# A change to a kernel

A Trainium2 kernel in raw Bass. Each change is traced through the code before it is run; then its result is given, and at the end why.

## The inputs

From the reference program:

~~~python
D_MODEL = 1024
BATCH = 1
SEQ = 512
DEPTH = 2
DEC_BATCH = 8
DEC_SEQ = 1
PAST_LEN = 1024
PAGE_SIZE = 128
N_A_LAYERS = DEPTH // 2
N_B_LAYERS = DEPTH - N_A_LAYERS
A_HEADS = 8
A_DK = D_MODEL // A_HEADS
A_DV = D_MODEL // A_HEADS
CONV_W = 4
CHUNK = 64
A_QKV = 2 * A_HEADS * A_DK + A_HEADS * A_DV
A_IN = A_QKV + A_HEADS * A_DV + 2 * A_HEADS
B_HEADS = 16
B_KV_HEADS = 4
B_HD = D_MODEL // B_HEADS
B_GROUP = B_HEADS // B_KV_HEADS
WINDOW = 128
BLOCK = 128
ROT_DIM = B_HD // 4
ROPE_THETA = 500000.0
D_FF = 2816
N_EXPERTS = 8
TOP_K = 2
D_FF_EXPERT = 1024
N_DENSE = (DEPTH + 1) // 2
N_MOE = DEPTH // 2
EPS = 1e-6
kernel_name = "yoco_gdn_swa_sink_moe_step"
~~~

The reference program's inputs, by name, type and shape:

~~~text
x_prompt: float32 [1, 512, 1024]
x_sample: float32 [8, 1, 1024]
state_conv: float32 [1, 8, 3, 3072]
state_delta: float32 [1, 8, 8, 128, 128]
cache_k_win: float32 [8, 128, 4, 64]
cache_v_win: float32 [8, 128, 4, 64]
a_norm: float32 [1, 1024]
a_w_in: float32 [1, 1024, 4112]
a_conv_w: float32 [1, 4, 3072]
a_A_log: float32 [1, 8]
a_dt_bias: float32 [1, 8]
a_o_norm: float32 [1, 128]
a_w_out: float32 [1, 1024, 1024]
kv_norm: float32 [1024]
w_kv: float32 [1024, 512]
k_norm: float32 [64]
b_norm: float32 [1, 1024]
b_w_q: float32 [1, 1024, 1024]
b_q_norm: float32 [1, 64]
b_sinks: float32 [1, 16]
b_w_o: float32 [1, 1024, 1024]
ffn_norm: float32 [2, 1024]
dense_w_gu: float32 [1, 1024, 5632]
dense_w_down: float32 [1, 2816, 1024]
moe_router: float32 [1, 1024, 8]
moe_router_b: float32 [1, 8]
moe_w_gu: float32 [1, 8, 1024, 2048]
moe_w_down: float32 [1, 8, 1024, 1024]
~~~

## The kernel

This version passes the check below. Parts that the changes do not touch are left out, as marked.

~~~python
from contextlib import ExitStack
import numpy as np
import concourse.bass as bass
from concourse import mybir
F32 = mybir.dt.float32
F32R = mybir.dt.float32r
I32 = mybir.dt.int32
ALU = mybir.AluOpType
ACT = mybir.ActivationFunctionType
AX = mybir.AxisListType.X
ds = bass.ds
D = 1024
KT = D // 128
TP, TS = 512, 8
NT = TP + TS
# ... lines 16 to 19 left out
NCH = TP // C
FF = 2816
NFF = FF // 128
NE, FE = 8, 1024
SLOTS = 160
BASE = 128
OVER = SLOTS - BASE
FAR = 65536
ROUNDS = -(-NT // SLOTS)
# ... lines 29 to 34 left out
WIDE = 16
CI, CONE, CU, CHALFEYE = (128 * i for i in range(4))
# ... lines 37 to 55 left out
VA, VKV, VB, VF, VO, VK, VQ = 0, 8, 16, 24, 40, 41, 42
# ... lines 57 to 64 left out
    at = i % 64
# ... lines 66 to 103 left out
    def __init__(self, eng, sem, base=0):
        self.eng, self.sem, self.base, self.k = eng, sem, base, 0
# ... lines 106 to 113 left out
def split_buffers(nc, ctx, name):
    return [ctx.enter_context(nc.sbuf_tensor(f"{name}_{part}", [128, KT, NT], F32R)) for part in ("hi", "lo")]
def placed(nc, name, shape, dt, at):
    return nc.alloc_sbuf_tensor_at(name, shape, dt, offset=at)
def shared_buffers(nc, ctx):
    c = Core()
    c.base = {}
    def sb(name, shape, dt=F32):
        c.base[name] = -(-nc.sbuf_base // 32) * 32
        return ctx.enter_context(nc.sbuf_tensor(name, shape, dt))
    c.sem = lambda name: nc.alloc_semaphore(name=name)
# ... lines 125 to 132 left out
    c.P = ctx.enter_context(nc.psum_tensor("P", [128, 8, 512], F32))
# ... lines 134 to 137 left out
def cols(c, at, n=128):
# ... lines 139 to 143 left out
def load_chunk(c, sp, number, s, src, wait=True):
# ... lines 145 to 160 left out
    for to, of in parts:
        sp.dma_start(to, of).then_inc(c.raw_loaded[s], 16)
# ... lines 163 to 171 left out
class Stream:
# ... lines 173 to 176 left out
    def piece(self, g, raw, *split):
# ... lines 178 to 180 left out
        to = lambda ap: ap.rearrange("p (k i g d) -> p k i g d", k=KT, i=2, g=2)[:, :, :, g]
# ... lines 182 to 184 left out
    def start(self, c, sp, wait=True):
# ... lines 186 to 200 left out
    def split_lo(self, nc, c, dve, i, j):
        dve.wait_ge(c.hi_done, self.number(i, j) + 1)
        for g in range(self.pieces):
            raw, hi, lo = self.piece(g, c.w_raw[:, j % 2], c.w_hi[:, j % 2], c.w_lo[:, j % 2])
            ins = nc.vector.tensor_tensor(lo, raw, hi.bitcast(F32), ALU.subtract)
        ins.then_inc(c.lo_done, 1)
# ... lines 207 to 216 left out
class Handover:
    def __init__(self, c, name, gain, x, rstd, late):
        self.gain, self.late = gain, late
# ... lines 220 to 225 left out
    def high(self, nc, c, act, k):
        nc.scalar.activation(self.x_hi[:, k], c.h[:, k], ACT.Copy, scale=self.factor(c, k)).then_inc(self.hi_ready, 1)
    def low(self, nc, c, dve, k):
        dve.wait_ge(self.hi_ready, k + 1)
        nc.vector.scalar_tensor_tensor(self.x_lo[:, k], c.h[:, k], self.factor(c, k), self.x_hi[:, k].bitcast(F32),
                                       ALU.mult, ALU.subtract).then_inc(self.lo_ready, 1)
# ... lines 232 to 262 left out
def load_phase(nc, c, io, L, st):
    xt, rows, crow, srow, junk = L.x_tokens, L.vector_rows, L.conv_rows, L.state_rows, L.square_junk
# ... lines 265 to 268 left out
    ab_cleared, L.ab_loaded = c.sem("gate_cleared"), c.sem("gate_loaded")
    ident = cols(c, CI)
    r = L.token_sums
    of_tokens = lambda t: c.P[:, 2 * t:2 * t + 2].rearrange("p b (k x) -> p (b k) x", k=KT // 2)
    with nc.Block() as block:
# ... lines 274 to 279 left out
        def _(sp):
# ... lines 281 to 287 left out
            for at, col in ((0, NQKV * 128 + D), (32, NQKV * 128 + D + AH)):
                sp.dma_start(L.ab_raw[:, :, at:at + AH], w_in[:, :, col:col + AH]).then_inc(L.ab_loaded, 16)
        @block.tensor
        def _(pe):
# ... lines 292 to 303 left out
            pe.transpose(c.P[:, 1, 0:NVEC], rows[0:NVEC, :], ident[0:NVEC, 0:NVEC]).then_inc(other, 1)
            pe.wait_ge(taken, 2)
            pe.transpose(c.P[:, 2, 0:96], crow[0:96, :], ident[0:96, 0:96]).then_inc(other, 1)
# ... lines 307 to 368 left out
def project_in_phase(nc, c, inward, st, L, ys, slot_tokens):
    sem = lambda s: c.sem(f"in_{s}")
# ... lines 371 to 378 left out
    with nc.Block() as block:
        @block.gpsimd
        def _(pool):
# ... lines 382 to 386 left out
            many = ROUNDS * NE * SLOTS * WIDE // 128
            pool.dma_start(slot_tokens.rearrange("(p a) w -> p (a w)", p=128), L.zeros[:, 0:many].bitcast(I32)).then_inc(cleared, 16)
# ... lines 389 to 412 left out
        def _(act):
# ... lines 414 to 433 left out
            nc.scalar.activation(L.ab_hi[:], L.ab_raw[:], ACT.Copy).then_inc(ab_hi_ready, 1)
# ... lines 435 to 453 left out
        def _(dve):
            dve.sem_inc(evacuated, 4)
# ... lines 456 to 481 left out
            nc.vector.tensor_tensor(L.ab_lo[:], L.ab_raw[:], L.ab_hi[:].bitcast(F32), ALU.subtract).then_inc(ab_lo_ready, 1)
# ... lines 483 to 518 left out
        ins = three_products(nc, out, w_hi[:, k], w_lo[:, k], c.x_hi[:, k], c.x_lo[:, k], k == 0, k == KT - 1)
# ... lines 520 to 522 left out
class Lane:
# ... lines 524 to 526 left out
        self.at = {who: 0 for who in steps}
# ... lines 528 to 532 left out
    def after(self, eng, i, **steps):
        if 0 <= i < NCH:
            for who, step in steps.items():
                eng.wait_ge(self.sems[who], i * len(self.steps[who]) + self.steps[who].index(step) + 1)
def delta_phase(nc, c, io, L, sp_next, early, split):
# ... lines 538 to 551 left out
    sem = lambda s: c.sem(f"delta_{s}")
# ... lines 553 to 558 left out
    L.s_stored, L.stored = s_stored, stored
    gates_pe, gates_dve = sem("gates_pe"), sem("gates_dve")
    ident, ones = cols(c, CI), cols(c, CONE)
    both = (0, 1)
    bank = lambda g, b: c.P[:, 4 * g + b].rearrange("p (h x) -> p h x", h=HL)
# ... lines 564 to 579 left out
    S = L.s_state
# ... lines 581 to 591 left out
    col = lambda i: L.s_col[:, 2 * i:2 * i + 2]
# ... lines 593 to 595 left out
    with nc.Block() as block:
# ... lines 597 to 616 left out
        def _(pool):
# ... lines 618 to 665 left out
                    chain[g].done(nc.gpsimd.tensor_tensor(big("S", g, n + 1), big("S", g, n), per_head(small("e_last", g, n)), ALU.mult),
                                  "pool", n, "S_dec")
# ... lines 668 to 674 left out
            def mask_deltas(k):
                pool.wait_ge(s_scored, 1)
                pool.wait_ge(s_scaled, 4)
                nc.gpsimd.tensor_tensor(d_mask[:, k], prod[:, k].unsqueeze(1).broadcast_to([128, TS, 128]),
                                        cols(c, CPLACE, TS).unsqueeze(2).broadcast_to([128, TS, 128]), ALU.mult).then_inc(s_masked, 1)
# ... lines 680 to 727 left out
        def _(pe):
# ... lines 729 to 736 left out
            def blocks(to, lhs, rhs):
# ... lines 738 to 774 left out
            def first(g, n):
# ... lines 776 to 987 left out
        def _(act):
# ... lines 989 to 1069 left out
            def sample_squares():
# ... lines 1071 to 1075 left out
                nc.scalar.activation(col(SO), col(SO), ACT.Sqrt, scale=1.0 / DK, bias=cols(c, CEPS, 1)).then_inc(s_rooted, 1)
# ... lines 1077 to 1130 left out
        def _(dve):
# ... lines 1132 to 1165 left out
            def first(g, n):
# ... lines 1167 to 1225 left out
            def sample_dots():
# ... lines 1227 to 1230 left out
                nc.vector.tensor_reduce(col(DOT), dots, AX, ALU.add).then_inc(s_given, 1)
            def sample_pads():
                dve.wait_ge(s_cleared, 3)
                for i, part in enumerate((1, 0)):
                    to = pads[i].rearrange("p (h b) j -> p h (b j)", b=TS)[:, :, ::TS + 1]
                    nc.vector.tensor_copy(to, tok(part)).then_inc(s_padded, 1)
            def sample_factors():
# ... lines 1238 to 1242 left out
                tt(col(C2), col(C2), col(DOT), ALU.mult).then_inc(s_scaled, 1)
            def sample_deltas():
# ... lines 1245 to 1248 left out
                tt(delta, delta, per_row(col(BETA)), ALU.mult).then_inc(s_scaled, 2)
                dve.wait_ge(s_scaled, 3)
                tt(prod, delta, per_row(col(SK)), ALU.mult).then_inc(s_scaled, 1)
# ... lines 1252 to 1255 left out
            def sample_norm():
                dve.wait_ge(s_rooted, 2)
                own_chain.link(nc.vector.reciprocal(col(SO), col(SO)))
                tt(out, out, per_row(col(SO)), ALU.mult).then_inc(s_scaled, 1)
# ... lines 1260 to 1392 left out
class Split:
    def __init__(self, c, src):
        self.src, self.hi_ready, self.low_ready = src, c.sem("split_hi_ready"), c.sem("split_low_ready")
    def high(self, nc, c, act, tiles):
        for k in tiles:
            nc.scalar.activation(c.x_hi[:, k], self.src[:, k], ACT.Copy).then_inc(self.hi_ready, 1)
    def wait_tile(self, c, pe, k):
        pe.wait_ge(self.low_ready, k + 1)
    def low(self, nc, c, dve, tiles):
        for k in tiles:
            dve.wait_ge(self.hi_ready, k + 1)
            nc.vector.tensor_tensor(c.x_lo[:, k], self.src[:, k], c.x_hi[:, k].bitcast(F32), ALU.subtract).then_inc(self.low_ready, 1)
def add_to_residual_phase(nc, c, name, st, sp_first, sp_next, split, onward, nxt):
    ready, evacuated = (c.sem(f"{name}_{s}") for s in ("ready", "evacuated"))
    with nc.Block() as block:
# ... lines 1408 to 1442 left out
        def _(dve):
            dve.sem_inc(evacuated, 4)
# ... lines 1445 to 1462 left out
def gate_up_tensor(nc, c, pe, number, at, ready, gate_read, up_read, j, norm=None):
# ... lines 1464 to 1476 left out
def dense_phase(nc, c, io, inward, st_gu, st_down, sp_next, L, onward, nxt, sems):
# ... lines 1478 to 1480 left out
    with nc.Block() as block:
# ... lines 1482 to 1498 left out
        def _(pe):
            def gu(i, first):
                for j in range(2):
                    if first and j == 1:
                        inward.sum_up(c, pe, 2)
                        pe.wait_ge(inward.mean_ready, 1)
                    gate_up_tensor(nc, c, pe, st_gu.number(i, j), i * 2 + j, ready, gate_read, up_read, j,
                                   inward if first and j == 0 else None)
# ... lines 1507 to 1521 left out
        def _(act):
# ... lines 1523 to 1525 left out
            def gu(i, first=False, last=False):
                for j in range(2):
# ... lines 1528 to 1531 left out
                    if first and j == 0:
# ... lines 1533 to 1536 left out
                    nc.scalar.activation(L.f_hi[:, i * 2 + j], L.sf[:, j], ACT.Copy).then_inc(f_hi_ready, 1)
            gu(0, first=True)
# ... lines 1539 to 1555 left out
        def _(dve):
            dve.sem_inc(gate_read, 2)
            dve.sem_inc(up_read, 2)
            dve.sem_inc(added, 2)
            for k in inward.late:
                inward.low(nc, c, dve, k)
            def gu(i, first=False, last=False):
                for j in range(2):
                    if last and j == 1:
                        st_down.split_lo(nc, c, dve, 0, 0)
                    else:
                        st_gu.split_lo(nc, c, dve, i, j + 1)
                    if first and j == 0:
# ... lines 1569 to 1577 left out
                    nc.vector.tensor_tensor(L.f_lo[:, i * 2 + j], L.sf[:, j], L.f_hi[:, i * 2 + j].bitcast(F32),
                                            ALU.subtract).then_inc(f_ready, 1)
            gu(0, first=True)
# ... lines 1581 to 1583 left out
            for q in range(chunks):
                if q + 1 < chunks:
                    st_down.split_lo(nc, c, dve, 0, q + 1)
                else:
                    nxt.split_lo(nc, c, dve, 0, 0)
# ... lines 1589 to 1595 left out
class ExpertChunks:
# ... lines 1597 to 1607 left out
        self.at = {what: m for m, what in enumerate(order)}
    def source(self, io, m):
# ... lines 1610 to 1612 left out
        half = slice(0, FE) if kind == "gate" else slice(FE, 2 * FE)
# ... lines 1614 to 1618 left out
    def split_hi(self, nc, act, r, m):
# ... lines 1620 to 1622 left out
        nc.scalar.activation(self.hi[m % 6], self.raw[s], ACT.Copy).then_inc(self.hi_done, 1)
    def split_lo(self, nc, dve, r, m):
        dve.wait_ge(self.hi_done, r * self.n + (m + 1))
        dve.wait_ge(self.used, r * self.n + (m + 3))
        nc.vector.tensor_tensor(self.lo[m % 6], self.raw[m % len(self.raw)], self.hi[m % 6].bitcast(F32),
                                ALU.subtract).then_inc(self.lo_done, 1)
# ... lines 1629 to 1632 left out
AHEAD = 5
def out_and_expert_phase(nc, c, io, L, st, xs, ys, slot_tokens):
    sem = lambda s: c.sem(f"moe_{s}")
    b_ready, added = sem("b_ready"), sem("added")
    (h_turned, h_copied, h_squared, gained, logits_ready, ms_ready, root_ready, rstd_ready, hs_ready, hs_stored, own, chosen_ready,
     counted, slots_ready, g_diff, g_exp, picked, indexed, index_ready, rel_ready) = (sem(s) for s in
        ("h_turned", "h_copied", "h_squared", "gained", "logits_ready", "ms_ready", "root_ready", "rstd_ready", "hs_ready",
         "hs_stored", "own", "chosen_ready", "counted", "slots_ready", "g_diff", "g_exp", "picked", "indexed", "index_ready",
         "rel_ready"))
    (round_open, passed, x_turned, x_scaled, xo_done, x_hi_done, x_lo_done, sg_done, f_done, f_turned, f_hi_done, f_lo_done,
     fo_done, y_act, y_dve, y_last, near_in, out_ready, stored) = (sem(s) for s in
# ... lines 1644 to 1649 stand in the diff
    NB = NCH + 1
    blocks = [(n, 128 if n < NCH else TS) for n in range(NB)]
    thirds = lambda ap: [ap[:, i * D:(i + 1) * D] for i in range(2)]
# ... lines 1653 to 1659 left out
    xg = [[x_hi[:, (2 * part + e) * KT * BASE:(2 * part + e + 1) * KT * BASE].rearrange("p (k s) -> p k s", k=KT) for e in range(2)]
          for part in range(2)]
    xg_hi, xg_lo = xg
    x_lo = c.x_lo[:].rearrange("p k t -> p (k t)").bitcast(F32)
    xr = [x_lo[:, e * D:(e + 1) * D] for e in range(2)]
    xr_over = [x_lo[0:OVER, (2 + e) * D:(3 + e) * D] for e in range(2)]
    x_f = c.pair[:].rearrange("p a t -> p (a t)")[:, 0:D]
    near = [x_lo[:, n * D:(n + 1) * D] for n in range(NCH)] + [x_f[0:TS]]
    far = [L.hs[0:rows, n] for n, rows in blocks]
    fo_t = c.scratch[:].rearrange("p a t -> p (a t)")[:, 0:256].rearrange("p (u s) -> p u s", u=2)
    of_k = lambda ap: ap.rearrange("p (k s) -> p k s", k=KT)
    wide = lambda bank: c.P[:, bank:bank + 2]
    flat2 = lambda ap: ap.rearrange("p (b f) -> p b f", b=2)
    gain = c.vec[:, VF + 8:VF + 8 + KT].unsqueeze(2)
    ident = cols(c, CI)
# ... lines 1675 to 1677 left out
    per_e = lambda ap: ap.unsqueeze(2).broadcast_to([128, NB, NE])
# ... lines 1679 to 1682 left out
    with nc.Block() as block:
        @block.sync
        def _(sp):
            st.rest(c, sp)
            bound = sp.alloc_register("sp_rounds")
            with sp.Fori(0, bound) as r:
                sp.sem_inc(round_open, 1)
                def store_y(e):
                    done = y_stored[e % 2] if e < NE - 1 else y_last
                    sp.wait_ge(y_act, r * NE + (e + 1))
                    sp.sem_inc(passed, 1)
                    if e < NE - 1:
                        sp.wait_ge(y_dve, r * (NE - 1) + (e + 1))
                        sp.sem_inc(passed, 1)
                    base = r * (NE * SLOTS) + e * SLOTS
                    sp.dma_start(ys[ds(base, BASE)], y_rows[e % 2][:, 0:D]).then_inc(done, 16)
                    for b in range(4):
                        sp.dma_start(ys[ds(base + BASE, OVER), b * 256:(b + 1) * 256],
                                     y_rows[e % 2][b * OVER:(b + 1) * OVER, D:D + 256]).then_inc(done, 16)
# ... lines 1702 to 1710 left out
                for done, n in ((y_stored[0], 320), (y_stored[1], 240), (y_last, 80)):
                    sp.wait_ge(done, r * n + n)
                    sp.sem_inc(passed, 1)
                load_bound(sp, bound)
            for n, rows in blocks:
                sp.wait_ge(out_ready, n + 1)
                to = io["y_prompt"][0, n * 128:(n + 1) * 128] if n < NCH else io["y_sample"].rearrange("b s d -> (b s) d")
                sp.dma_start(to, L.h_tok[0:rows, n]).then_inc(stored, 16)
            sp.wait_ge(stored, 16 * NB)
        @block.gpsimd
        def _(pool):
            pool.wait_ge(hs_stored, 16 * NB)
# ... lines 1723 to 1731 stand in the diff
                def read_table():
                    of_slot = slot_tokens[ds(r * (NE * SLOTS), NE * SLOTS)].rearrange("(e s) w -> s e w", e=NE)
                    pool.wait_ge(table_out, r * (32 * NB) + 32 * NB)
                    pool.sem_inc(passed, 1)
                    pool.dma_start(L.index[:, 2:NE], of_slot[0:BASE, 2:NE, 0], allow_slow_non_contiguous=True).then_inc(table_in, 16)
                    pool.dma_start(L.index[0:OVER, NE + 2:2 * NE], of_slot[BASE:SLOTS, 2:NE, 0], allow_slow_non_contiguous=True).then_inc(table_in, 16)
# ... lines 1738 to 1746 stand in the diff
                        pool.indirect_dma_start(out=slot_tokens[:, :],
                                                out_offset=bass.IndirectOffsetOnAxis(ap=row_of[0:rows, n:n + 1], axis=0),
# ... lines 1749 to 1758 stand in the diff
                    pool.sem_inc(passed, 1)
                for n, rows in blocks:
                    gather_y(near[n], L.lo_row, n, rows, near_in)
                pool.wait_ge(y_last, r * 80 + 80)
                pool.sem_inc(passed, 1)
                for n, rows in blocks:
                    gather_y(far[n], L.hi_row, n, rows, far_in[n])
                for n, rows in blocks:
                    pool.wait_ge(far_in[n], r * 16 + 16)
                    pool.sem_inc(passed, 1)
                pool.wait_ge(near_in, r * (16 * NB) + 16 * NB)
                pool.sem_inc(passed, 1)
                load_bound(pool, bound)
        @block.tensor
        def _(pe):
            pe.sem_inc(w.used, 8)
# ... lines 1775 to 1785 left out
            def turn_and_score(g):
# ... lines 1787 to 1789 left out
                for n, rows in blocks:
                    to = c.P[:, 4, n * 128:(n + 1) * 128] if n < NCH else c.P[0:rows, 5, 0:128]
                    ins = pe.transpose(to, c.h[:, g, n * 128:n * 128 + rows], ident)
# ... lines 1793 to 1795 left out
                for n, rows in (blocks[0], blocks[NCH], *blocks[1:NCH]):
# ... lines 1797 to 1804 left out
            pe.wait_ge(chosen_ready, 1)
            pe.matmul(c.P[:, 7, 0:NB * NE], cols(c, CU), flat(chosen), start=True, stop=False)
            pe.wait_ge(chosen_ready, 2)
# ... lines 1808 to 1830 stand in the diff
                        pe.transpose(c.P[:, bank + t // 4, t % 4 * 128:t % 4 * 128 + 128], sg[:, t * 128:(t + 1) * 128], ident)
                    for u in range(2):
                        ins = pe.transpose(c.P[:, over, 256 + u * 128:256 + (u + 1) * 128],
                                           sg[:, FE + u * 128:FE + (u + 1) * 128], ident)
                    ins.then_inc(f_turned, 1)
                def products(kind, e, p, bank, over, at, hi, lo, extra):
# ... lines 1837 to 1848 left out
                    def more(used):
                        for t in pair:
                            m = w.at[kind, e, t]
                            pe.wait_ge(w.lo_done, r * w.n + (m + 1))
                            for b in range(4):
                                ins = pe.matmul(c.P[b * OVER:(b + 1) * OVER, over, at:at + 256], extra(t),
# ... lines 1855 to 1864 left out
                        yield
                def project(kind, e, p, bank, at):
                    return products(kind, e, p, bank, 6, at, xg_hi[e % 2], xg_lo[e % 2], lambda t: L.xo[:, e % 2, t])
# ... lines 1868 to 1883 stand in the diff
                                pe.wait_ge(y_dve, r * (NE - 1) + (e - 1))
                            turn_f(e - 1, 4, 7)
                    for p in range(4):
# ... lines 1887 to 1893 left out
                    if e:
                        pe.wait_ge(f_lo_done, r * NE + e)
                        pe.wait_ge(fo_done, r * NE + e)
                        for p in range(4):
                            for _ in down(e - 1, p, 4, 7, L.f_hi, L.f_lo, fo_t):
                                if p == 0 and e < NE - 1:
                                    pe.wait_ge(xo_done, r * NE + (e + 2))
                            if e == NE - 1 and p == 1:
                                turn_f(e, 0, 6)
                pe.wait_ge(f_lo_done, r * NE + NE)
                pe.wait_ge(fo_done, r * NE + NE)
                for p in range(4):
# ... lines 1906 to 1911 stand in the diff
            nc.scalar.activation(L.table[:], cols(c, CONE, 1), ACT.Sqrt)
            def squares(g):
                act.wait_ge(h_copied, g + 1)
                for n, rows in blocks:
                    at = slice(g * 128, (g + 1) * 128)
# ... lines 1917 to 1930 left out
            for n in range(NB + 1):
                if n < NB:
                    rows = blocks[n][1]
                    nc.scalar.activation(L.hs[0:rows, n], L.h_tok[0:rows, n], ACT.Copy,
                                         scale=rstd[0:rows, n:n + 1]).then_inc(hs_ready, 1)
                if n:
                    rows = blocks[n - 1][1]
                    act.wait_ge(hs_ready, n)
                    act.dma_start(xs[(n - 1) * 128:(n - 1) * 128 + rows], L.hs[0:rows, n - 1]).then_inc(hs_stored, 16)
            act.wait_ge(g_diff, 1)
            nc.scalar.activation(g2, g2, ACT.Exp).then_inc(g_exp, 1)
            nc.scalar.activation(L.table[:], cols(c, CONE, 1), ACT.Silu)
            act.wait_ge(b_ready, KT)
# ... lines 1944 to 1958 stand in the diff
                        w.wait_used(act, r, m)
                        if e:
                            act.wait_ge(f_turned, r * NE + e)
                        nc.scalar.activation(flat2(sg[:, 0:FE]), wide(0), ACT.Silu)
                        nc.scalar.activation(sg[:, FE:FE + 256], c.P[:, 6, 0:256], ACT.Silu).then_inc(sg_done, 1)
                    if kind == "down" and q == KT - 1:
# ... lines 1965 to 1967 left out
                        if e < NE - 1:
                            nc.scalar.activation(y_rows[e % 2][:, 0:512], c.P[:, 4], ACT.Copy).then_inc(y_act, 1)
                        else:
                            nc.scalar.activation(flat2(y_rows[e % 2][:, 0:D]), wide(2), ACT.Copy)
                            nc.scalar.activation(y_rows[e % 2][:, D:D + 256], c.P[:, 6, 0:256], ACT.Copy).then_inc(y_act, 1)
                    if m + AHEAD < w.n:
                        w.split_hi(nc, act, r, m + AHEAD)
                    if (kind, q) == ("gate", 3) and e:
                        high_f(e - 1, 4, L.f_hi[:])
                    if (kind, q) == ("up", 3) and e < NE - 1:
                        high_x(e + 1)
                    if (kind, e, q) == ("down", NE - 2, 3):
                        high_f(NE - 1, 0, xg_hi[0])
                load_bound(act, bound)
        @block.vector
        def _(dve):
            chain = Chain(dve, own)
            tt = lambda to, a, b, op: chain.link(nc.vector.tensor_tensor(to, a, b, op))
            ts = lambda to, a, s0, s1, *ops: chain.link(nc.vector.tensor_scalar(to, a, s0, s1, *ops))
            stt = lambda to, a, s, b, o0, o1: chain.link(nc.vector.scalar_tensor_tensor(to, a, s, b, o0, o1))
            reduce = lambda to, a, op: chain.link(nc.vector.tensor_reduce(to, a, AX, op))
            chain.link(nc.vector.memset(L.r_sum[:], float(D)))
            chain.link(nc.vector.memset(L.r_work[:], 0.0))
            nc.vector.tensor_copy(L.token_ids[:], cols(c, CTOK, NB).unsqueeze(2).broadcast_to([128, NB, WIDE]))
            nc.vector.tensor_copy(L.token_hi[:], cols(c, CTOK, NB).unsqueeze(2).broadcast_to([128, NB, 2]))
            nc.vector.tensor_tensor(L.router[:], L.router[:], gain.broadcast_to([128, KT, NE]), ALU.mult).then_inc(gained, 1)
            def take(g):
                dve.wait_ge(h_turned, g + 1)
                at = slice(g * 128, (g + 1) * 128)
                nc.vector.tensor_copy(L.h_tok[:, 0:NCH, at], c.P[:, 4].rearrange("p (n f) -> p n f", n=NCH))
                nc.vector.tensor_copy(L.h_tok[0:TS, NCH, at], c.P[0:TS, 5, 0:128]).then_inc(h_copied, 1)
            for g in range(KT):
                if g % 2 == 0 and g < KT - 2:
                    st.split_lo(nc, c, dve, 0, g // 2 + 1)
# ... lines 2002 to 2014 left out
            for n, rows in blocks:
# ... lines 2016 to 2019 left out
            number = cols(c, CEXP, NE).unsqueeze(1).broadcast_to([128, NB, NE])
# ... lines 2021 to 2033 left out
            dve.sem_inc(chosen_ready, 1)
# ... lines 2035 to 2037 left out
            dve.sem_inc(chosen_ready, 1)
            nc.vector.tensor_tensor(g2, m2, m1, ALU.subtract).then_inc(g_diff, 1)
# ... lines 2040 to 2045 left out
            stt(slots, cand, float(SLOTS * (NE - 1)), slots, ALU.mult, ALU.add)
            stt(tmp, chosen, float(FAR), slots, ALU.mult, ALU.add)
            stt(flat(rel), flat(tmp), -float(FAR + 1), cols(c, CFIRST, NB * NE), ALU.add, ALU.subtract)
            def pick(e):
# ... lines 2050 to 2062 stand in the diff
            reduce(most, c.P[:, 6, 64:64 + NE], ALU.max)
            ts(more, most, float(SLOTS), 1.0, ALU.is_gt, ALU.add)
            for r in range(2, ROUNDS):
                if r < ROUNDS - 1:
                    stt(more, most, float(SLOTS * r), more, ALU.is_gt, ALU.add)
                else:
                    nc.vector.scalar_tensor_tensor(L.rounds[:], most, float(SLOTS * r), more, ALU.is_gt, ALU.add)\
                        .then_inc(slots_ready, 1)
# ... lines 2071 to 2083 stand in the diff
                    dve.wait_ge(f_hi_done, r * NE + (e + 1))
# ... lines 2085 to 2101 stand in the diff
                        w.wait_used(dve, r, m)
                        dve.wait_ge(sg_done, r * NE + (e + 1))
                        nc.vector.tensor_tensor(flat2(sg[:, 0:FE]), flat2(sg[:, 0:FE]), wide(2), ALU.mult)
                        nc.vector.tensor_tensor(sg[:, FE:FE + 256], sg[:, FE:FE + 256], c.P[:, 6, 256:512],
# ... lines 2106 to 2112 left out
                    if m + AHEAD < w.n:
                        w.split_lo(nc, dve, r, m + AHEAD)
                    if (kind, q) == ("gate", 4) and e:
                        low_f(e - 1, 4, 7, L.f_hi[:], L.f_lo[:], fo_t.rearrange("p u s -> p (u s)"))
                    if kind == "up" and e < NE - 1:
                        if q == 3:
                            low_x(e + 1)
                        if q == 4:
# ... lines 2121 to 2131 stand in the diff
            chain.link(nc.vector.reciprocal(g1, g1))
            tt(g2, g2, g1, ALU.mult)
            tt(one, one, per_e(g1), ALU.mult)
# ... lines 2135 to 2145 left out
            for n, rows in blocks:
# ... lines 2147 to 2150 left out
            for n, rows in blocks:
# ... lines 2152 to 2170 left out
def score(nc, c, pe, L, i):
    blk, j, _ = place_of(i)
    keys = 128 * tiles_of(i)
    to = score_bank(c, i)
    for g in range(2):
        pe.matmul(to[:, 2 * g:2 * g + 2], L.ident_r[:], L.mask_r[:, :, 256 - keys:256], start=True, stop=False)
    for t in range(2):
        for g in range(2):
            rows = slice(g * HD, g * HD + HD)
            ins = pe.matmul(to[:, 2 * g + t], L.q[rows, first_tile(i) + t, blk * 128:(blk + 1) * 128],
# ... lines 2181 to 2184 left out
        self.nc, self.c, self.L = nc, c, L
# ... lines 2186 to 2196 left out
        nc, L = self.nc, self.L
# ... lines 2198 to 2214 left out
def project_phase(nc, c, io, inward, other, st_kv, st_q, nxt, sp_next, L):
    sem = lambda s: c.sem(f"kvq_{s}")
# ... lines 2217 to 2219 left out
    L.sinks_ready, L.cache_stored, L.v_in, L.r_in = sem("sinks_ready"), sem("cache_stored"), v_in, small_in
    L.weights = Weights(nc, c, L)
    L.turned_q = turned
    L.scored, mask_ready, L.one_q, blank = sem("scored"), sem("mask_ready"), sem("one_q"), sem("blank")
# ... lines 2224 to 2233 left out
    ident = cols(c, CI)
# ... lines 2235 to 2238 left out
    with nc.Block() as block:
        @block.sync
        def _(sp):
            sp.dma_start(L.sinks[:], io["b_sinks"].broadcast_to([128, BH])).then_inc(small_in, 16)
            sp.dma_start(L.router[:], io["moe_router"][0].rearrange("(k p) e -> p k e", p=128)).then_inc(small_in, 16)
            sp.dma_start(L.r_bias[:], io["moe_router_b"].broadcast_to([128, NE])).then_inc(small_in, 16)
# ... lines 2245 to 2259 left out
        def _(pool):
# ... lines 2261 to 2268 left out
            nc.gpsimd.tensor_tensor(c.w_lo[:, 0], c.w_raw[:, 0], c.w_hi[:, 0].bitcast(F32), ALU.subtract).then_inc(c.lo_done, 1)
            attend_on_gpsimd(pool)
        @block.tensor
        def _(pe):
# ... lines 2273 to 2276 left out
            def side_work(name):
# ... lines 2278 to 2285 left out
                elif name in ("cache0", "cache1"):
                    pe.wait_ge(k_in, 16)
                    for i in range(8):
                        b, j = i // 2 + 4 * int(name[-1]), i % 2
                        ins = pe.transpose(c.P[:, 6 + i // 4, i % 4 * 128:i % 4 * 128 + 128], L.k_cache[:, b, j * 128:(j + 1) * 128], ident)
                elif name == "v":
                    pe.wait_ge(evacuated, N_KV)
                    for blk in range(NCH):
                        for j in range(2):
                            ins = pe.transpose(c.P[:, 6 + blk // 2, blk % 2 * 256 + j * 128:blk % 2 * 256 + j * 128 + 128],
                                               L.kv[:, 2 + j, blk * 128:(blk + 1) * 128], ident)
# ... lines 2297 to 2300 left out
                elif name == "k_rows":
                    pe.wait_ge(turned, 2)
                    for j in range(2):
                        pe.transpose(c.P[:, 6, j * 128:(j + 1) * 128], L.kv[:, j, TP - WIN:TP], ident)
                    for part in range(2):
                        for j in range(2):
                            ins = pe.transpose(c.P[0:TS, 7, part * 256 + j * 128:part * 256 + (j + 1) * 128], L.kv[:, 2 * part + j, TP:NT], ident)
# ... lines 2308 to 2349 left out
        def _(act):
# ... lines 2351 to 2393 left out
            nc.scalar.activation(L.mask_r[:], cols(c, CMASK, 256).unsqueeze(1).broadcast_to([128, 2, 256]), ACT.Copy).then_inc(mask_ready, 1)
# ... lines 2395 to 2417 left out
        def _(dve):
# ... lines 2419 to 2469 left out
            nc.vector.tensor_copy(L.ident_r[:], ident).then_inc(mask_ready, 1)
# ... lines 2471 to 2512 left out
            finish_q7(slice(0, TP)).then_inc(turned, 1)
            attend_on_vector(dve)
def attend_parts(nc, c, L):
    sem = lambda s: c.sem(f"attend_{s}")
# ... lines 2517 to 2525 left out
    at, blocks = place_of, tiles_of
# ... lines 2527 to 2530 left out
    ident = cols(c, CI)
# ... lines 2532 to 2536 left out
    def on_tensor(pe):
# ... lines 2538 to 2577 left out
        def one_turn():
            pe.wait_ge(one_p, 1)
            pe.transpose(a[:, 0:128], p[:, 0:128], ident)
            pe.transpose(b2[0:TS, 0:128], p[:, 136:144], ident).then_inc(one_ready, 1)
# ... lines 2582 to 2590 left out
        def one_turn_back():
            pe.wait_ge(one_picked, 1)
            pe.transpose(a[:, 0:128], p[:, 0:128], ident).then_inc(one_ready, 1)
# ... lines 2594 to 2602 left out
    def on_scalar(act):
        def take_turned(i):
# ... lines 2605 to 2607 left out
            nc.scalar.activation(L.probs_t[:, i % 2, 0], c.P[:, 4], ACT.Copy).then_inc(placed_act, 1)
        def high(u):
            act.wait_ge(valued, 2 * u + 2)
            nc.scalar.activation(c.x_hi[x_at(u)], out(u), ACT.Copy).then_inc(out_hi, 1)
# ... lines 2612 to 2615 left out
        def one_copy():
            act.wait_ge(one_ready, 2)
            nc.scalar.activation(pT[:].rearrange("p (b w) -> p b w", b=2)[:, :, 0:128].rearrange("p b (c r) -> p b c r", c=4)[:, :, :, 0:BH],
                                 a[:, 0:128].rearrange("p (c b h) -> p b c h", c=4, b=2), ACT.Copy).then_inc(one_copied, 1)
            nc.scalar.activation(new_pT[0:TS], b2[0:TS, 0:128], ACT.Copy).then_inc(one_copied, 1)
        def one_high():
            act.wait_ge(one_ready, 4)
            for g in range(2):
                nc.scalar.activation(by_tile(c.x_hi, g), of_one(g), ACT.Copy).then_inc(one_hi, 1)
# ... lines 2625 to 2636 left out
    def on_vector(dve):
# ... lines 2638 to 2647 left out
        def low(u):
            dve.wait_ge(out_hi, u + 1)
            nc.vector.tensor_tensor(c.x_lo[x_at(u)], out(u), c.x_hi[x_at(u)].bitcast(F32), ALU.subtract).then_inc(out_lo, 1)
        def one_limit():
# ... lines 2652 to 2655 left out
            nc.vector.tensor_tensor(st[:, 2:3], L.sink_rows[:], st[:, 0:1], ALU.subtract).then_inc(one_max, 1)
# ... lines 2657 to 2697 left out
def decoder_step(nc, io):
# ... lines 2699 to 2711 left out
    xs = nc.dram_tensor("token_rows", [NT, D], F32).ap()
    ys = nc.dram_tensor("expert_out", [ROUNDS * NE * SLOTS, D], F32).ap()
    slot_tokens = nc.dram_tensor("slot_tokens", [ROUNDS * NE * SLOTS, WIDE], I32).ap()
    with ExitStack() as whole:
        c = shared_buffers(nc, whole)
        before = nc.snapshot_sems()
        L = Layer()
        def alloc(ctx, tag="", **shapes):
            return [ctx.enter_context(nc.sbuf_tensor(name + tag, shape, F32R if name.endswith(("_hi", "_lo")) else F32))
                    for name, shape in shapes.items()]
        nothing = lambda sp: None
        with ExitStack() as layer_a:
# ... lines 2724 to 2728 left out
            def based(name, shape):
                c.base[name] = -(-nc.sbuf_base // 32) * 32
                return layer_a.enter_context(nc.sbuf_tensor(name, shape, F32))
# ... lines 2732 to 2817 left out
        L.router, L.r_bias = alloc(whole, router=[128, KT, NE], r_bias=[128, NE])
        cosg_at = -(-nc.sbuf_base // 32) * 32
        L.cosg, L.rotg = alloc(whole, cosg=[128, NT], rotg=[128, 128])
# ... lines 2821 to 2835 left out
        with ExitStack() as ctx:
# ... lines 2837 to 2867 left out
            L.index = ctx.enter_context(nc.sbuf_tensor("index", [128, 2 * NE], I32))
# ... lines 2869 to 2879 left out
def kernel(**inputs):
# ... lines 2881 to 2886 left out
    for name in _INS:
        a = _np.ascontiguousarray(given[name])
        arrays[f"in_{name}_dram"] = a
        io[name] = nc.dram_tensor(f"in_{name}_dram", a.shape, F32, kind="ExternalInput").ap()
    for i, (name, shape) in enumerate(_OUTS):
        io[name] = nc.dram_tensor(f"out_{i}_dram", shape, F32, kind="ExternalOutput").ap()
# ... lines 2893 to 2895 left out
~~~

## The check

Each version is built for the chip and then run in the instruction-level simulator with its race detector on. The run must end, and the outputs must be finite and agree with the reference within bounds. A version can fail by a data race, a semaphore race, a deadlock, NaN or inf, wrong values, a read of memory that it has not written, or a refusal by the build. The simulator fills memory that was never written with NaN and refuses most reads of bytes that still belong to an earlier tile.

## Change 1, to the kernel above

~~~diff
--- before.py
+++ after.py
@@ -1644,6 +1644,7 @@
         ("round_open", "passed", "x_turned", "x_scaled", "xo_done", "x_hi_done", "x_lo_done", "sg_done", "f_done", "f_turned",
          "f_hi_done", "f_lo_done", "fo_done", "y_act", "y_dve", "y_last", "near_in", "out_ready", "stored"))
     x_loaded = [sem("x_loaded0"), sem("x_loaded1")]
+    xo_loaded, xo_turned = [sem("xo_loaded0"), sem("xo_loaded1")], sem("xo_turned")
     table_out, table_in = sem("table_out"), sem("table_in")
     y_stored = [sem("y_stored0"), sem("y_stored1")]
     far_in = [sem(f"far_in{n}") for n in range(NCH + 1)]
@@ -1723,9 +1724,13 @@
             bound = pool.alloc_register("pool_rounds")
             with pool.Fori(0, bound) as r:
                 def gather_x(e):
-                    for to, at in ((xr[e % 2], L.index[:, e:e + 1]), (xr_over[e % 2], L.index[0:OVER, NE + e:NE + e + 1])):
-                        pool.indirect_dma_start(out=to, out_offset=None, in_=xs[:, :],
-                                                in_offset=bass.IndirectOffsetOnAxis(ap=at, axis=0)).then_inc(x_loaded[e % 2], 16)
+                    pool.indirect_dma_start(out=xr[e % 2], out_offset=None, in_=xs[:, :],
+                                            in_offset=bass.IndirectOffsetOnAxis(ap=L.index[:, e:e + 1], axis=0))\
+                        .then_inc(x_loaded[e % 2], 16)
+                def gather_over(e):
+                    pool.indirect_dma_start(out=xr_over[e % 2], out_offset=None, in_=xs[:, :],
+                                            in_offset=bass.IndirectOffsetOnAxis(ap=L.index[0:OVER, NE + e:NE + e + 1], axis=0))\
+                        .then_inc(xo_loaded[e % 2], 16)
                 def gather_y(to, at, n, rows, done):
                     pool.indirect_dma_start(out=to, out_offset=None, in_=ys[:, :],
                                             in_offset=bass.IndirectOffsetOnAxis(ap=at[0:rows, n:n + 1], axis=0)).then_inc(done, 16)
@@ -1738,9 +1743,12 @@
                     pool.wait_ge(table_in, r * 32 + 32)
                     pool.sem_inc(passed, 1)
                 for e in range(2):
-                    pool.wait_ge(index_ready, r * 2 + (e + 1))
+                    pool.wait_ge(index_ready, r * 4 + (2 * e + 1))
                     pool.sem_inc(passed, 1)
                     gather_x(e)
+                    pool.wait_ge(index_ready, r * 4 + (2 * e + 2))
+                    pool.sem_inc(passed, 1)
+                    gather_over(e)
                 pool.wait_ge(slots_ready, 1)
                 for row_of in (L.lo_row, L.hi_row):
                     for n, rows in blocks:
@@ -1749,10 +1757,11 @@
                                                 in_=L.token_ids[0:rows, n], in_offset=None).then_inc(table_out, 16)
                 read_table()
                 for e in range(2, NE):
-                    pool.wait_ge(x_turned, r * NE + (e - 1))
+                    pool.wait_ge(xo_turned, r * NE + (e - 1))
                     pool.sem_inc(passed, 1)
                     gather_x(e)
-                pool.wait_ge(x_turned, r * NE + NE)
+                    gather_over(e)
+                pool.wait_ge(xo_turned, r * NE + NE)
                 pool.sem_inc(passed, 1)
                 for done, n in ((y_stored[0], 320), (y_stored[1], 240)):
                     pool.wait_ge(done, r * n + n)
@@ -1808,23 +1817,27 @@
             pe.matmul(c.P[:, 7, 0:NB * NE], cols(c, CONE), flat(past), start=False, stop=True).then_inc(counted, 1)
             pe.matmul(c.P[:, 6, 64:64 + NE], cols(c, CONE), past[:, NCH], start=True, stop=False)
             pe.matmul(c.P[:, 6, 64:64 + NE], cols(c, CONE), chosen[:, NCH], start=False, stop=True).then_inc(counted, 1)
+            def index(e, bank, picks):
+                pe.wait_ge(picked, picks)
+                for first, many, col in ((0, BASE, 0), (BASE, OVER, 2)):
+                    for n, rows in blocks:
+                        ins = pe.matmul(c.P[0:many, bank, col:col + 2], L.pick_hi[0:rows, e, n, first:first + many],
+                                        L.token_hi[0:rows, n], start=(n == 0), stop=(n == NCH))
+                    ins.then_inc(indexed, 1)
+            index(0, 5, 1)
             bound = pe.alloc_register("pe_rounds")
             with pe.Fori(0, bound) as r:
-                def index(e, bank, at):
-                    pe.wait_ge(picked, r * 2 + (e + 1))
-                    for first, many, col in ((0, BASE, 2 * at), (BASE, OVER, 2 * at + 2)):
-                        for n, rows in blocks:
-                            ins = pe.matmul(c.P[0:many, bank, col:col + 2], L.pick_hi[0:rows, e % 2, n, first:first + many],
-                                            L.token_hi[0:rows, n], start=(n == 0), stop=(n == NCH))
-                    ins.then_inc(indexed, 1)
                 def turn_x(e):
-                    pe.wait_ge(x_loaded[e % 2], r * 128 + 32 * (e // 2 + 1))
+                    pe.wait_ge(x_loaded[e % 2], r * 64 + 16 * (e // 2 + 1))
                     for k in range(KT):
-                        pe.transpose(c.P[:, k // 4, k % 4 * 128:k % 4 * 128 + 128], xr[e % 2][:, k * 128:(k + 1) * 128], ident)
+                        ins = pe.transpose(c.P[:, k // 4, k % 4 * 128:k % 4 * 128 + 128], xr[e % 2][:, k * 128:(k + 1) * 128], ident)
+                        if k % 4 == 3:
+                            ins.then_inc(x_turned, 1)
+                    pe.wait_ge(xo_loaded[e % 2], r * 64 + 16 * (e // 2 + 1))
                     for k in range(KT):
                         ins = pe.transpose(c.P[:, 7, 256 + k * OVER:256 + (k + 1) * OVER],
                                            xr_over[e % 2][:, k * 128:(k + 1) * 128], ident[0:OVER, 0:OVER])
-                    ins.then_inc(x_turned, 1)
+                    ins.then_inc(xo_turned, 1)
                 def turn_f(e, bank, over):
                     pe.wait_ge(f_done, r * NE + (e + 1))
                     for t in range(FE // 128):
@@ -1868,16 +1881,20 @@
                 def down(e, p, bank, over, hi, lo, fo):
                     return products("down", e, p, bank, over, 0, hi, lo, lambda t: fo[:, t % 2, t // 2 * OVER:(t // 2 + 1) * OVER])
                 pe.wait_ge(round_open, r + 1)
-                index(0, 2, 0)
-                index(1, 3, 0)
+                index(1, 3, r * 2 + 2)
                 turn_x(0)
                 for e in range(NE):
-                    pe.wait_ge(x_lo_done, r * NE + (e + 1))
-                    pe.wait_ge(xo_done, r * NE + (e + 1))
+                    pe.wait_ge(x_lo_done, r * (NE + 1) + (e + 2 if e else 1))
+                    if e:
+                        pe.wait_ge(xo_done, r * NE + (e + 1))
                     for p in range(4):
+                        if e == 0 and p == 2:
+                            pe.wait_ge(x_lo_done, r * (NE + 1) + 2)
                         for _ in project("gate", e, p, 0, 0):
                             if p == 0 and e:
                                 pe.wait_ge(f_done, r * NE + e)
+                            if p == 0 and e == 0:
+                                pe.wait_ge(xo_done, r * NE + 1)
                         if p == 1 and e:
                             if e >= 2:
                                 pe.wait_ge(y_act, r * NE + (e - 1))
@@ -1906,6 +1923,7 @@
                     for _ in down(NE - 1, p, 2, 6, xg_hi[0], xg_lo[0], L.xo[:, 0].rearrange("p k s -> p (k s)")
                                   .rearrange("p (u s) -> p u s", u=2)):
                         pass
+                index(0, 5, r * 2 + 3)
                 load_bound(pe, bound)
         @block.scalar
         def _(act):
@@ -1944,15 +1962,19 @@
             bound = act.alloc_register("act_rounds")
             with act.Fori(0, bound) as r:
                 def high_x(e):
-                    act.wait_ge(x_scaled, r * NE + (e + 1))
+                    act.wait_ge(x_scaled, r * (NE + 1) + (e + 2))
                     nc.scalar.activation(xg_hi[e % 2], of_k(x_f), ACT.Copy).then_inc(x_hi_done, 1)
+                def high_first(at, n):
+                    act.wait_ge(x_scaled, r * (NE + 1) + n)
+                    nc.scalar.activation(xg_hi[0][:, at], of_k(x_f)[:, at], ACT.Copy).then_inc(x_hi_done, 1)
                 def high_f(e, bank, to):
                     act.wait_ge(f_turned, r * NE + (e + 1))
                     nc.scalar.activation(to.rearrange("p (b t) s -> p b (t s)", b=2), wide(bank), ACT.Copy).then_inc(f_hi_done, 1)
                 act.wait_ge(round_open, r + 1)
                 for m in range(AHEAD):
                     w.split_hi(nc, act, r, m)
-                high_x(0)
+                high_first(slice(0, 4), 1)
+                high_first(slice(4, KT), 2)
                 for m in range(w.n):
                     kind, e, q = w.order[m]
                     if (kind, q) == ("gate", KT - 1):
@@ -2050,13 +2072,18 @@
                 shape = [128, NB, SLOTS]
                 nc.vector.tensor_tensor(L.pick_hi[:, e % 2], cols(c, CIOTA, SLOTS).unsqueeze(1).broadcast_to(shape),
                                         rel[:, :, e:e + 1].broadcast_to(shape), ALU.is_equal).then_inc(picked, 1)
+            def take_index(e, bank, done):
+                dve.wait_ge(indexed, done)
+                nc.vector.tensor_copy(L.index[:, e:e + 1], c.P[:, bank, 0:1]).then_inc(index_ready, 1)
+                dve.wait_ge(indexed, done + 1)
+                nc.vector.tensor_copy(L.index[0:OVER, NE + e:NE + e + 1], c.P[0:OVER, bank, 2:3]).then_inc(index_ready, 1)
             pick(0)
-            pick(1)
             stt(kept, chosen, -float(FAR), slots, ALU.mult, ALU.add)
             reduce(lo_slot, kept, ALU.min)
             reduce(hi_slot, tmp, ALU.max)
             ts(L.lo_row[:], lo_slot, float(FAR), None, ALU.add)
             ts(L.hi_row[:], hi_slot, -float(FAR), None, ALU.add)
+            take_index(0, 5, 1)
             dve.wait_ge(counted, 2)
             most, more = m1[:, 0:1], m1[:, 1:2]
             dve.wait_ge(g_diff, 1)
@@ -2071,13 +2098,16 @@
             bound = dve.alloc_register("dve_rounds")
             with dve.Fori(0, bound) as r:
                 def low_x(e):
-                    dve.wait_ge(x_turned, r * NE + (e + 1))
+                    dve.wait_ge(x_turned, r * (2 * NE) + (2 * e + 2))
                     nc.vector.tensor_tensor(of_k(x_f), wide(0).rearrange("p b (k s) -> p (b k) s", k=4),
                                             gain.broadcast_to([128, KT, BASE]), ALU.mult).then_inc(x_scaled, 1)
+                    over_x(e)
+                def over_x(e):
+                    dve.wait_ge(xo_turned, r * NE + (e + 1))
                     nc.vector.tensor_tensor(L.xo[:, e % 2], c.P[:, 7, 256:512].rearrange("p (k s) -> p k s", k=KT),
                                             gain.broadcast_to([128, KT, OVER]), ALU.mult).then_inc(xo_done, 1)
                 def lower_x(e):
-                    dve.wait_ge(x_hi_done, r * NE + (e + 1))
+                    dve.wait_ge(x_hi_done, r * (NE + 1) + (e + 2))
                     nc.vector.tensor_tensor(xg_lo[e % 2], of_k(x_f), xg_hi[e % 2].bitcast(F32),
                                             ALU.subtract).then_inc(x_lo_done, 1)
                 def low_f(e, bank, over, hi, lo, fo):
@@ -2085,17 +2115,27 @@
                     rows = lambda ap: ap.rearrange("p (b t) s -> p b (t s)", b=2)
                     nc.vector.tensor_tensor(rows(lo), wide(bank), rows(hi.bitcast(F32)), ALU.subtract).then_inc(f_lo_done, 1)
                     nc.vector.tensor_copy(fo, c.P[:, over, 256:512]).then_inc(fo_done, 1)
-                def take_index(e, bank):
-                    dve.wait_ge(indexed, r * 2 + (e + 1))
-                    nc.vector.tensor_copy(L.index[:, e:e + 1], c.P[:, bank, 0:1])
-                    nc.vector.tensor_copy(L.index[0:OVER, NE + e:NE + e + 1], c.P[0:OVER, bank, 2:3]).then_inc(index_ready, 1)
+                def low_first(at, n):
+                    dve.wait_ge(x_turned, r * (2 * NE) + n)
+                    nc.vector.tensor_tensor(of_k(x_f)[:, at], c.P[:, n - 1].rearrange("p (k s) -> p k s", k=4),
+                                            gain[:, at].broadcast_to([128, 4, BASE]), ALU.mult).then_inc(x_scaled, 1)
+                def lower_first(at, n):
+                    dve.wait_ge(x_hi_done, r * (NE + 1) + n)
+                    nc.vector.tensor_tensor(xg_lo[0][:, at], of_k(x_f)[:, at], xg_hi[0][:, at].bitcast(F32),
+                                            ALU.subtract).then_inc(x_lo_done, 1)
                 dve.wait_ge(round_open, r + 1)
-                take_index(0, 2)
-                take_index(1, 3)
-                for m in range(AHEAD):
+                pick(1)
+                for m in range(3):
                     w.split_lo(nc, dve, r, m)
-                low_x(0)
-                lower_x(0)
+                first_half, second_half = slice(0, 4), slice(4, KT)
+                low_first(first_half, 1)
+                low_first(second_half, 2)
+                lower_first(first_half, 1)
+                over_x(0)
+                lower_first(second_half, 2)
+                for m in range(3, AHEAD):
+                    w.split_lo(nc, dve, r, m)
+                take_index(1, 3, r * 4 + 3)
                 for m in range(w.n):
                     kind, e, q = w.order[m]
                     if (kind, q) == ("up", KT - 1):
@@ -2121,11 +2161,11 @@
                             lower_x(e + 1)
                     if (kind, e, q) == ("down", NE - 2, 4):
                         low_f(NE - 1, 0, 6, xg_hi[0], xg_lo[0], L.xo[:, 0].rearrange("p k s -> p (k s)"))
-                dve.wait_ge(indexed, r * 2 + 2)
+                dve.wait_ge(indexed, r * 4 + 4)
                 nc.vector.tensor_scalar(flat(rel), flat(rel), -float(NE * SLOTS), None, ALU.add).then_inc(rel_ready, 1)
                 dve.wait_ge(rel_ready, r + 1)
                 pick(0)
-                pick(1)
+                take_index(0, 5, r * 4 + 5)
                 load_bound(dve, bound)
             dve.wait_ge(g_exp, 1)
             ts(g1, g2, 1.0, None, ALU.add)
~~~

### Trace

1. Hunks in order.
- New semaphores `xo_loaded[2]`, `xo_turned`.
- Pool: `gather_x` split into `gather_x` (128 rows, `x_loaded`) and `gather_over` (32 rows, `xo_loaded`); the `index_ready` waits use 4 per round; the `x_turned` waits become `xo_turned`.
- PE: `index(e, bank, picks)` moved out of the loop, with columns 0:2 and 2:4 of one bank and an `indexed` increment per group; `index(0, 5, 1)` before the loop, `index(1, 3, r*2+2)` in it, `index(0, 5, r*2+3)` at its end. `turn_x` signals `x_turned` per bank 0, 1 and `xo_turned` for bank 7. The e=0 gate waits in halves.
- ACT: `high_first` twice instead of `high_x(0)`; counts are 9 per round.
- DVE: `take_index` waits twice; `pick(1)` moved into the round; `low_first`, `lower_first`, `over_x` added; `split_lo` reordered; `take_index(0, 5, r*4+5)` at the round's end.

2. Do the `picked` counts fit? Before the loop `pick(0)` gives 1, and `index(0,5,1)` takes it. Round 0: `pick(1)` gives 2 and `index(1,3,2)` takes it; the tail `pick(0)` gives 3 and `index(0,5,3)` takes it. Round 1: 4, then 5. A middle round r uses 2r+2 and 2r+3. They match.

3. `indexed` and `index_ready`. Each `index` call now gives 2 to `indexed`: 1,2 before the loop, 3,4 for expert 1, 5,6 at the tail of round 0, then 7,8 and 9,10. DVE waits for 1,2, then 4r+3, 4r+4, then 4r+5, 4r+6. `index_ready` climbs the same way, and Pool waits for 4r+1 to 4r+4. The values agree. Each semaphore has one incrementing engine.

4. Can the new tail block? PE's `index(0,5,r*2+3)` waits for the tail `pick(0)`, which DVE reaches after `indexed >= r*4+4`, given by `index(1)` at the round's start. DVE then waits for PE's tail groups. No cycle. Before the loop, DVE issues `pick(0)` ahead of `take_index(0,5,1)`, so none there either.

5. Are `pick_hi` and `L.index` overwritten too early? `pick_hi[:,0]` is rewritten after DVE has taken both groups of the previous `index(0)`. `pick_hi[:,1]` is rewritten in the next round, after the wait for 4r+4. `L.index` column 0 is rewritten at the tail, after `x_turned` and `xo_turned` of expert 0 have passed through DVE, which means that both gathers have landed. `read_table` fills columns 2:NE and NE+2:2NE, disjoint from 0, 1, NE and NE+1. Both are safe.

6. Halves of expert 0. `turn_x(0)` fills bank 0 for k=0..3, increments `x_turned`, then fills bank 1. `low_first(first_half, 1)` reads `c.P[:, 0]` while PE may write bank 1: different banks. `low_first(second_half, 2)` reads bank 1 at `x_turned` 16r+2. `x_scaled` gives 9r+1, 9r+2, and then `high_x(1)` waits for 9r+3; `x_hi_done` is the same. `lower_first` gives `x_lo_done` 9r+1 and 9r+2. PE's gate starts at 9r+1 and writes banks 0 and 1, but DVE issued both `low_first` reads before the first `lower_first`, so its completion comes after those reads. At p=2 the second half is awaited. Bank 7 is read by `over_x(0)`; `xo_done` 8r+1 is waited for before the first extra product. Expert 7: `x_lo_done` 9r+9. These agree.

7. Gathers: `x_loaded[e%2]` gets 4 increments of 16 per round, 64, and PE waits for 64r+16(e//2+1). For e=6 or 7 that is 64r+64. `xo_loaded` is the same. Can expert e's increments mix with those of e-2? Pool issues e only after `xo_turned >= e-1`, so expert e-2 has landed. Closed.

8. Bank 5 at the tail: expert 6's output there is read on DVE (y_dve), and ACT's `high_f(6, 4, …)` is awaited by DVE's `low_f`. Tail `pick(0)` is behind both on DVE, so earlier readers of bank 5 are done when PE writes. Bank 3 at the head is behind `round_open`, which SP gives after `y_last`, hence after ACT's read of `wide(2)`.

9. What of the two groups inside one `index` call? PE's first group writes `c.P[0:128, 5, 0:2]`, and its fifth matmul increments `indexed`. PE then issues, with no wait, five matmuls into `c.P[0:32, 5, 2:4]`. DVE has `dve.wait_ge(indexed, done)` and then `tensor_copy(L.index[:, e:e + 1], c.P[:, bank, 0:1])`, which reads all 128 partitions of bank 5, quadrant 0 included. Only the next line waits for `done + 1`. So a DVE read of bank 5, quadrant 0, and TensorE writes to bank 5, quadrant 0, have nothing between them. Disjoint columns do not help: the Trainium skill, under PSUM bank collisions, says that a TensorE write and a VectorE read on one bank and quadrant at once raise an error, whether or not they touch the same bytes.

10. Does any other line order them? Before the loop DVE does reduces between `pick(0)` and the take, which makes an overlap less likely but orders nothing. At the round's tail DVE issues `pick(0)` and immediately waits for r*4+5. PE's first group can only start after that pick, so DVE is normally parked on the wait and is released as PE enters the second group: the overlap is practically built in. The old code put `ins.then_inc(indexed, 1)` after both groups, so its reads had no such partner. The printed code also guards this hazard elsewhere: the wait for `f_done` before gate extras enter bank 6 columns 0:256 protects a DVE read of columns 256:512, and `xo_done` guards bank 7 likewise.

11. Could the second group's start flag damage the first group's values? It clears bits and not data, and the first group has finished by then. Values would be right, so a wrong-value outcome is not the first symptom. `index(1,3,…)` has the same shape, but DVE takes it only after `x_turned` and `xo_turned` of expert 0, which PE gives after both groups.

12. Weighing: counts, buffer reuse and liveness close. The unordered pair of step 9 stands in both `index(0, 5, …)` calls, first at `index(0, 5, 1)`, and nearly overlaps in time at the tail. The forecast is a race report: a PSUM bank conflict on bank 5 between PE's matmuls for the 32 overflow slots and DVE's copy of column 0. The remaining doubt is whether the detector counts disjoint columns of a bank as a conflict.

Verdict before the run: it fails with a data race (chance of passing: 14 in 100).

### Result

The version failed with a data race.

~~~text
PsumBankConflict: PSUM bank conflict (core 0): DVE READ(P) and the earlier PE WRITE(P) both use PSUM bank 5, partitions 0-31, and nothing orders them: the earlier instruction is PE instruction #8300 and engine DVE is only synchronized with PE instructions through #8296.
Prior Instruction I-11785 :  PE Matmult out=[dt.float32@P_set+2562:[[4096, 32], [1, 2]]] in=[dt.float32r@token_hi_moe_set+6:[[10, 128], [1, 2]], dt.float32r@pick_hi_moe_set+608:[[1600, 128], [1, 32]]] start_tensor_calc=False stop_tensor_calc=False tile_size=(128, 32) tile_position=(0, 0) 
Current Instruction I-16265 : DVE TensorCopy wait:S[moe_indexed]>=1 out=[dt.int32@index_set:[[16, 128], [1, 1]]] in=[dt.float32@P_set+2560:[[4096, 128], [1, 1]]]  update:S[moe_index_ready]++1
~~~

## Trying a fix

Step 9 found this fault. DVE's copy from P+2560, bank 5 column 0, waits only for `moe_indexed` >= 1 and so knows PE through #8296; #8300 belongs to the second group, at column 2. `take_index` is to await both groups, which mends both `index(0, 5, …)` calls.

~~~diff
--- before.py
+++ after.py
@@ -2074,7 +2074,6 @@
                                         rel[:, :, e:e + 1].broadcast_to(shape), ALU.is_equal).then_inc(picked, 1)
             def take_index(e, bank, done):
-                dve.wait_ge(indexed, done)
+                dve.wait_ge(indexed, done + 1)
                 nc.vector.tensor_copy(L.index[:, e:e + 1], c.P[:, bank, 0:1]).then_inc(index_ready, 1)
-                dve.wait_ge(indexed, done + 1)
                 nc.vector.tensor_copy(L.index[0:OVER, NE + e:NE + e + 1], c.P[0:OVER, bank, 2:3]).then_inc(index_ready, 1)
             pick(0)
~~~

With `done + 1` awaited first, both DVE copies follow the last matmul of either group, in bank 5 and in bank 3. PE issues both groups without waiting for DVE in between, so no deadlock arises. All counts stay, and Pool can still issue the 128-row gather ahead of the overflow gather. The remaining risk is a second fault in the half-wise start of expert 0 or the round's tail, which the early stop hid. Chance of passing: 85 in 100.

The patched version passed the check.

The run confirms that the bank conflict is gone and that the check finds no second fault in the halved start of expert 0 or the round's tail; the patched version was not run on a chip. "All counts stay" holds for the increments and for the waits on PE, ACT and Pool; DVE no longer waits for `indexed` at `done`.

The patch cures the fault: both copies now follow both groups. It gives up one part of the change, the copy of column 0 while PE fills columns 2:4; nothing waits for the first group alone any more. The separate copies and gathers stay.

## Why change 1 failed

The deciding rule is in the Trainium skill, the PSUM page: two engines on one bank and quadrant at once raise PSUM_COLLISION even at disjoint columns, and colliding reads mostly return wrong data. A chip is exposed whenever the two overlap in time (not run).

In the earlier kernel the only `indexed` increment of a call followed both groups, so DVE's copies could not start while PE was still writing the bank.

The trace in hindsight. Step 9 decided it, with the right pair, bank and quadrant. The report comes from the call before the loop, which step 12 put first; step 10's favoured overlap at the round's tail was not needed, because the checker reports missing order.

Step 11 is false for a chip: "Values would be right". The start flag indeed clears only bits, but a colliding reader mostly gets wrong data.

The counts of steps 2, 3, 6 and 7 recount correctly. The patched version keeps all of them except DVE's waits on `indexed` for the first group of each call, which step 3 lists as 1, 4r+3 and 4r+5. Step 10's `f_done` example and step 8's `y_dve` reader rest partly on left-out lines.

The result settles step 12's doubt: disjoint columns of one bank count as a conflict.

To carry over. When one semaphore increment after several PSUM matmul groups is split into one per group so that a reader starts earlier, check that the later groups write another bank, or at least another quadrant, than the one being read; disjoint columns do not separate them. If they share it, either the reader has to wait for the last group that writes there, or PE has to wait for the reader before it starts the later group.
